# A change to a kernel

A Trainium2 kernel in Tile. Each change is traced through the code before it is run; then its result is given, and at the end why.

## The inputs

From the reference program:

~~~python
D_MODEL = 1024
BATCH = 1
SEQ = 512
DEPTH = 2
DEC_BATCH = 1
DEC_SEQ = 32
PAST_LEN = 256
CHUNK = 64
Q_BLOCK = 128
MIX_WIDTH = D_MODEL
FOX_HEADS = 8
FOX_HEAD_DIM = MIX_WIDTH // 2 // FOX_HEADS
FOX_WIDTH = FOX_HEADS * FOX_HEAD_DIM
MLA_HEADS = 4
MLA_NOPE_DIM = 128
MLA_ROPE_DIM = 64
MLA_V_DIM = MIX_WIDTH // 2 // MLA_HEADS
MLA_WIDTH = MLA_HEADS * MLA_V_DIM
MLA_Q_RANK = 256
MLA_KV_RANK = 128
ROPE_THETA = 10000.0
N_MEM = 256
X_HEADS = 4
X_HEAD_DIM = D_MODEL // X_HEADS
D_FF = 4 * D_MODEL
EPS = 1e-6
FORGET_BIAS = 2.0
IN_SPLITS = [FOX_WIDTH, 2 * FOX_WIDTH, 3 * FOX_WIDTH, 3 * FOX_WIDTH + FOX_HEADS,
             3 * FOX_WIDTH + FOX_HEADS + MLA_Q_RANK,
             3 * FOX_WIDTH + FOX_HEADS + MLA_Q_RANK + MLA_KV_RANK]
IN_COLS = 3 * FOX_WIDTH + FOX_HEADS + MLA_Q_RANK + MLA_KV_RANK + MLA_ROPE_DIM
kernel_name = "hybrid_fox_mla_streaming_encoder_step"
~~~

The reference program's inputs, by name, type and shape:

~~~text
x_prompt: float32 [1, 512, 1024]
x_sample: float32 [1, 32, 1024]
mem_prompt: float32 [1, 256, 1024]
cache_fox_k: float32 [2, 1, 256, 8, 64]
cache_fox_v: float32 [2, 1, 256, 8, 64]
cache_fox_logf: float32 [2, 1, 256, 8]
cache_mla_ckv: float32 [2, 1, 256, 128]
cache_mla_krope: float32 [2, 1, 256, 64]
cache_mem_k: float32 [2, 1, 256, 4, 256]
cache_mem_v: float32 [2, 1, 256, 4, 256]
norm_mix: float32 [2, 1024]
w_in: float32 [2, 1024, 1992]
b_forget: float32 [2, 8]
mla_q_norm: float32 [2, 256]
w_uq: float32 [2, 256, 768]
mla_kv_norm: float32 [2, 128]
w_ukv: float32 [2, 128, 1024]
w_out: float32 [2, 1024, 1024]
norm_cross: float32 [2, 1024]
norm_mem: float32 [2, 1024]
w_xq: float32 [2, 1024, 1024]
w_mk: float32 [2, 1024, 1024]
w_mv: float32 [2, 1024, 1024]
w_xo: float32 [2, 1024, 1024]
norm_mlp: float32 [2, 1024]
w_up: float32 [2, 1024, 4096]
w_down: float32 [2, 4096, 1024]
norm_final: float32 [1024]
~~~

## The kernel

This version passes the check below. Parts that the changes do not touch are left out, as marked.

~~~python
from contextlib import ExitStack
import numpy as np
import concourse.bass as bass
import concourse.tile as tile
from concourse import mybir
F32 = mybir.dt.float32
F32R = mybir.dt.float32r
BF16 = mybir.dt.bfloat16
AF = mybir.ActivationFunctionType
ALU = mybir.AluOpType
AX = mybir.AxisListType
L = 2
# ... lines 13 to 15 left out
NT = NP + NS
PAST = 256
HALF = NT // 2
# ... lines 19 to 24 left out
G_MIX, G_CROSS, G_MEM, G_MLP, G_FIN = 0, 16, 32, 48, 64
# ... lines 26 to 28 left out
GATE = slice(64, 96)
def halves(ap):
    return ap.rearrange("p (a b) -> p a b", a=2)
class Program:
    def __init__(self, ctx, tc, io):
        self.ctx, self.tc, self.nc, self.io = ctx, tc, tc.nc, io
        self.order = []
        self.raw = {}
# ... lines 37 to 39 left out
    def setup(self):
# ... lines 41 to 45 left out
        self.tp = ctx.enter_context(tc.tile_pool(name="tp", bufs=5))
        self.rp = ctx.enter_context(tc.tile_pool(name="rp", bufs=2))
# ... lines 48 to 69 left out
    def open_mixers(self, l):
# ... lines 71 to 77 left out
        self.mla_ctx, p = self.pool(f"mla{l}", "right")
# ... lines 79 to 111 left out
    def late_loads(self):
# ... lines 113 to 117 left out
        self.mask_f = self.t_tile("maskf")
        nc.sync.dma_start(out=self.mask_f[:, :288], in_=io["masks"])
    def late_constants(self):
# ... lines 121 to 123 left out
    def load_weights(self, upto):
        while self.n_loaded <= min(upto, len(self.order) - 1):
# ... lines 126 to 128 left out
            t = self.wraw.tile([128, 1024], F32, tag="raw", name="raw")
            self.nc.sync.dma_start(out=t[:, :n], in_=ap)
            self.raw[i] = t
            self.n_loaded += 1
    def split_piece(self, i, j):
        nc = self.nc
        self.load_weights(i)
        _, pieces, spare = self.order[i]
        out = self.split.setdefault(i, [None] * len(pieces))
        if out[j] is not None:
            return
        off, n = sum(pieces[:j]), pieces[j]
        if spare:
# ... lines 142 to 145 left out
        r = self.raw[i][:, off:off + n]
        nc.scalar.copy(h[:, :n], r)
# ... lines 148 to 150 left out
        if None not in out:
            self.raw.pop(i)
            self.n_split += 1
            self.load_weights(self.n_split + 1)
    def split_weights(self, upto, part=None):
        upto = min(upto, len(self.order) - 1)
        while self.n_split <= upto:
            i = self.n_split
            for j in range(len(self.order[i][1])):
                if part is not None and i == upto and j >= part:
                    return
                self.split_piece(i, j)
    def add_weights(self, ap, pieces, spare=False):
        self.order.append((ap, pieces, spare))
        return len(self.order) - 1
    def mm3(self, outs, wh, wl, ah, al, cols, start, stop):
        nc = self.nc
        trio = ((wl, ah), (wh, ah), (wh, al))
        for n, (w, a) in enumerate(trio):
            for o, (c0, c1) in zip(outs, cols):
                nc.tensor.matmul(o, w, a[:, c0:c1], start=start and n == 0, stop=stop and n == 2)
    def dense(self, ap, m, ah, al, evac, ntok=NT, kt=KT, ahead=1, spare=False, turns=False):
        per = 512 // m if m == 128 else kt // 2
        idx = self.add_weights(ap, [per * m] * (kt // per), spare)
        cols = [(0, HALF), (HALF, NT)] if ntok == NT else [(0, ntok)]
        st = {}
        def step(k, part=range(2)):
            if k == 0 and part[0] == 0:
                if ahead:
                    self.split_weights(idx)
                st["w"] = self.split[idx]
                if spare:
                    st["ps"] = [self.ps_t.tile([128, 512], F32, tag="pt", name="pds") for _ in range(2)]
                else:
                    st["ps"] = self.ps_d.tile([128, 2, 512], F32, tag="d", name="pd")
            if ahead and k in (1, 4):
# ... lines 187 to 189 left out
            outs = [(st["ps"][j][:m] if spare else st["ps"][:m, j])[:, :c1 - c0] for j, (c0, c1) in enumerate(cols)
                    if j in part]
            self.mm3(outs, h[:, o:o + m], lo[:, o:o + m], ah(k), al(k), [c for j, c in enumerate(cols) if j in part],
# ... lines 193 to 195 left out
        if turns:
            steps = []
            for j in range(2):
                steps += [(0.35, lambda k=k, j=j: step(k, [j])) for k in range(kt)]
                steps += [(0, lambda j=j: evac(j, st["ps"]))]
            return steps
        cost = 0.7 if ntok == NT else 0.33
        return [(cost, lambda k=k: step(k)) for k in range(kt)] + [(0, lambda: evac(st["ps"]))]
    def rsqrt(self, out, acc, scale, eps_col, eps, cols=((0, HALF), (HALF, NT))):
        nc = self.nc
        parts = []
        for c0, c1 in cols:
            ps = self.ps_s.tile([128, 512], F32, tag="s", name="pn")
            nc.tensor.matmul(ps[:, :c1 - c0], self.ones, acc[:, c0:c1], start=True, stop=True)
            parts.append((ps[:, :c1 - c0], slice(c0, c1)))
        n = cols[-1][1]
        l = self.t_tile("lt")
        for ps, c in parts:
            nc.scalar.activation(l[:, c], ps, AF.Ln, bias=self.eps[:, eps_col:eps_col + 1], scale=scale)
        nc.scalar.activation(out[:, :n], l[:, :n], AF.Exp, scale=-0.5)
        for ps, c in parts:
            nc.vector.scalar_tensor_tensor(l[:, c], ps, eps / scale, out[:, c], ALU.add, ALU.mult)
        nc.vector.scalar_tensor_tensor(l[:, :n], l[:, :n], -0.5 * scale, out[:, :n], ALU.mult, ALU.mult)
        nc.vector.scalar_tensor_tensor(out[:, :n], l[:, :n], 1.5, out[:, :n], ALU.add, ALU.mult)
    def split_x(self, k, goff):
# ... lines 221 to 223 left out
        nc.scalar.activation(self.Ah[:, k], x, AF.Copy, scale=g)
        nc.vector.scalar_tensor_tensor(self.Al[:, k], x, g, self.Ah[:, k].bitcast(F32), ALU.mult, ALU.subtract)
    def prep(self, k, goff):
        self.split_x(k, goff)
        self.square(k)
    def square(self, k):
# ... lines 230 to 234 left out
        else:
            sq = self.tp.tile([128, NT], F32, tag="t", name="sq")
            nc.scalar.activation(sq, x, AF.Square)
            nc.gpsimd.tensor_tensor(self.acc, self.acc, sq, ALU.add)
    def norm(self):
        self.R = self.rp.tile([128, NT], F32, tag="r", name="R")
        self.rsqrt(self.R, self.acc, 1.0 / D, 0, EPS)
    def softmax(self, ps, rows, n, P):
        nc = self.nc
        nm = self.sm.tile([128, 1], F32, tag="nm", name="nm")
        nc.vector.tensor_reduce(nm[:rows], ps[:rows, :n], AX.X, ALU.max, negate=True)
        ss = self.sm.tile([128, 1], F32, tag="ss", name="ss")
        nc.scalar.activation(P[:rows, :n], ps[:rows, :n], AF.Exp, bias=nm[:rows], accum_out=ss[:rows])
        return P, rows, n, ss
    def scale(self, P, rows, n, ss):
        nc = self.nc
        ri = self.sm.tile([128, 1], F32, tag="ri", name="ri")
        nc.vector.reciprocal(ri[:rows], ss[:rows])
        nc.vector.tensor_scalar(P[:rows, :n], P[:rows, :n], ri[:rows], None, ALU.mult)
# ... lines 254 to 256 left out
    def put_mixed(self, kt, cols, ps, rows=slice(0, 128)):
        nc = self.nc
        nc.scalar.copy(self.Bh[rows, kt, cols], ps)
        nc.vector.tensor_tensor(self.Bl[rows, kt, cols], ps, self.Bh[rows, kt, cols].bitcast(F32), ALU.subtract)
    def transposed(self, P, i, PT):
# ... lines 262 to 266 left out
        nc.scalar.copy(PT[:, 0:n, i * 128:(i + 1) * 128], pt[:, 0:n])
# ... lines 268 to 272 left out
    def sample_transposed(self, P, rows):
# ... lines 274 to 276 left out
        nc.tensor.transpose(pt[:32, 0, :rows], P[:rows, 0:32], self.ident[:rows, :rows])
        for j in range(2):
            nc.tensor.transpose(pt[:, 1 + j, :rows], P[:rows, 32 + j * 128:160 + j * 128], self.ident[:rows, :rows])
        v = PTs[:, :3 * rows].rearrange("p (b r) -> p b r", b=3)
        nc.scalar.copy(v[:32, 0], pt[:32, 0, :rows])
        nc.vector.tensor_copy(v[:, 1:3], pt[:, 1:3, :rows])
        return v
    def fox(self, l, pair, F):
        nc = self.nc
        st = {}
        units = []
        for hh in range(2):
            for i in range(4):
                def first(hh=hh, i=i):
# ... lines 291 to 293 left out
                    for m, (q, k, r) in enumerate(((self.Q1, self.K1, 96), (self.Q2, self.K2, 128))):
# ... lines 295 to 297 left out
                def mid(hh=hh, i=i):
                    st[hh, i] = self.scale(*st[hh, i])
# ... lines 300 to 303 left out
                units.append([first, mid, second, []])
        def last():
            pv = self.ps_t.tile([128, 512], F32, tag="pt", name="pv")
            blocks = [list(self.pv_blocks(st["PT", hh])) for hh in range(2)]
# ... lines 308 to 311 left out
            self.put_mixed(pair, slice(0, 512), pv)
# ... lines 313 to 321 left out
        def smid():
            st["s"] = self.scale(*st["s"])
        def ssecond():
            st["sT"] = self.sample_transposed(st.pop("s"), 64)
        def slast():
# ... lines 327 to 332 left out
            self.put_mixed(pair, slice(NP, NT), o)
        units.append([sfirst, smid, ssecond, [slast]])
        return units
    def mla(self, l, pair, F):
        nc = self.nc
        st = {}
        units = []
        for hh in range(2):
            for i in range(4):
                def first(hh=hh, i=i):
# ... lines 343 to 345 left out
                    for m, (q, r) in enumerate(((self.Qr1, 128), (self.Qr2, 64))):
# ... lines 347 to 350 left out
                def mid(hh=hh, i=i):
                    st[hh, i] = self.scale(*st[hh, i])
# ... lines 353 to 356 left out
                def last(hh=hh):
# ... lines 358 to 360 left out
                    self.put_mixed(4 + 2 * pair + hh, slice(0, 512), pv)
                units.append([first, mid, second, [last] if i == 3 else []])
        def sfirst():
            ps = self.ps_s.tile([128, 512], F32, tag="s", name="Ss")
            for hh in range(2):
                r = slice(64 * hh, 64 * hh + 64)
# ... lines 367 to 370 left out
        def smid():
            st["s"] = self.scale(*st["s"])
        def ssecond():
            st["sT"] = self.sample_transposed(st.pop("s"), 64)
        def slast():
# ... lines 376 to 380 left out
                                     start=b == 0, stop=b == 2)
            kt = 4 + 2 * pair
            ob = o[:, 0:2, :32]
            nc.scalar.copy(self.Bh[:, kt:kt + 2, NP:NT], ob)
            nc.vector.tensor_tensor(self.Bl[:, kt:kt + 2, NP:NT], ob, self.Bh[:, kt:kt + 2, NP:NT].bitcast(F32), ALU.subtract)
        units.append([sfirst, smid, ssecond, [slast]])
        return units
    def cross(self, l, h, F):
        nc = self.nc
        st = {}
        units = []
        for i in range(4):
            def first(i=i):
                ps = self.ps_s.tile([128, 512], F32, tag="s", name="S")
                for k in range(2):
                    qh, ql = [x[:, i * 128:(i + 1) * 128] for x in F["q", h, k]]
                    kh, kl = self.KMh[:, 2 * h + k], self.KMl[:, 2 * h + k]
                    for m, (a, b) in enumerate(((ql, kh), (qh, kh), (qh, kl))):
                        nc.tensor.matmul(ps[:, :256], a, b, start=k == 0 and m == 0, stop=k == 1 and m == 2)
                st[i] = self.softmax(ps, 128, 256, self.p_tile())
            def mid(i=i):
                st[i] = self.scale(*st[i])
            def second(i=i):
                if i == 0:
                    st["PT"] = [self.cross_pool.tile([128, 2, 512], F32R, tag=n, name=n, bufs=2) for n in ("PTh", "PTl")]
                P = st.pop(i)
                pt = self.ps_t.tile([128, 4, 128], F32, tag="pt", name="pt")
                for j in range(2):
                    nc.tensor.transpose(pt[:, j], P[:, j * 128:(j + 1) * 128], self.ident)
                ph, pl = [x[:, :, i * 128:(i + 1) * 128] for x in st["PT"]]
                nc.scalar.copy(ph, pt[:, 0:2])
                nc.vector.tensor_tensor(pl, pt[:, 0:2], ph.bitcast(F32), ALU.subtract)
            units.append([first, mid, second, []])
        def last(m):
            pv = self.ps_t.tile([128, 512], F32, tag="pt", name="pv")
            for j in range(2):
                c = slice(h * 256 + m * 128, h * 256 + (m + 1) * 128)
                vh, vl = self.VMh[:, j, c], self.VMl[:, j, c]
                ph, pl = [x[:, j] for x in st["PT"]]
                for n, (a, b) in enumerate(((vl, ph), (vh, ph), (vh, pl))):
                    nc.tensor.matmul(pv, a, b, start=j == 0 and n == 0, stop=j == 1 and n == 2)
            self.put_mixed(2 * h + m, slice(0, 512), pv)
        units[-1][3] = [lambda: last(0), lambda: last(1)]
        if h % 2 == 1:
            def sfirst():
                ps = self.ps_s.tile([128, 512], F32, tag="s", name="Ss")
                for hh in range(2):
                    for k in range(2):
                        nc.tensor.matmul(ps[32 * hh:32 * hh + 32, :256], F["qs", h - 1 + hh, k],
                                         F["ck", h - 1 + hh][:, k * 256:(k + 1) * 256], start=k == 0, stop=k == 1)
                st["s"] = self.softmax(ps, 64, 256, self.p_tile())
            def smid():
                st["s"] = self.scale(*st["s"])
            def ssecond():
                P = st.pop("s")
                pt = self.ps_t.tile([128, 4, 128], F32, tag="pt", name="pts")
                PTs = self.pp.tile([128, 192], F32, tag="pts", name="PTs", bufs=1)
                for j in range(2):
                    nc.tensor.transpose(pt[:, j, :64], P[:64, j * 128:(j + 1) * 128], self.ident[:64, :64])
                v = PTs[:, :128].rearrange("p (b r) -> p b r", b=2)
                nc.scalar.copy(v, pt[:, 0:2, :64])
                st["sT"] = v
            def slast():
                o = self.ps_t.tile([128, 4, 128], F32, tag="pt", name="os")
                for hh in range(2):
                    for m in range(2):
                        for j in range(2):
                            c = j * 256 + m * 128
                            nc.tensor.matmul(o[:, 2 * hh + m, :32], F["cv", h - 1 + hh][:, c:c + 128],
                                             st["sT"][:, j, 32 * hh:32 * hh + 32], start=j == 0, stop=j == 1)
                kt = 2 * (h - 1)
                ob = o[:, :, :32]
                nc.scalar.copy(self.Bh[:, kt:kt + 4, NP:NT], ob)
                nc.vector.tensor_tensor(self.Bl[:, kt:kt + 4, NP:NT], ob,
                                        self.Bh[:, kt:kt + 4, NP:NT].bitcast(F32), ALU.subtract)
            units.insert(4 if h == 1 else 0, [sfirst, smid, ssecond, [slast]])
# ... lines 457 to 467 stand in the diff
    def rope(self, t, rows, out):
        nc = self.nc
        n = rows // 32
        sw = self.tp.tile([128, NT], F32, tag="t", name="sw")
        for b in range(n):
            s = b ^ 1
# ... lines 474 to 489 stand in the diff
        nc.sync.dma_start(out=LF[f, NT:NK], in_=io["c_logf"][l])
        a, e = self.CC[:, 0:NT], self.qn[0]
        nc.vector.tensor_scalar(a[f], st["kr"][f], self.g[f, G_BF + l:G_BF + l + 1], None, ALU.add)
        nc.vector.scalar_tensor_tensor(e[f], a[f], -1.0, a[f], ALU.mult, ALU.min)
        nc.scalar.activation(e[f], e[f], AF.Exp)
        nc.scalar.activation(e[f], e[f], AF.Ln, bias=1.0)
    def gate_sums(self, l, st):
        nc, io = self.nc, self.io
        LF, C, f = self.Kn[0], self.Kn[1], GATE
        nc.vector.scalar_tensor_tensor(LF[f, 0:NT], self.CC[f, 0:NT], 0.0, self.qn[0][f], ALU.min, ALU.subtract)
        nc.sync.dma_start(out=io["o_lf"][l], in_=LF[64:72, 0:NT])
        nc.vector.tensor_tensor_scan(C[f, 0:NP], LF[f, 0:NP], LF[f, 0:NP], 0.0, ALU.add, ALU.bypass)
        nc.vector.tensor_tensor_scan(C[f, NT:NK], LF[f, NT:NK], LF[f, NT:NK], 0.0, ALU.add, ALU.bypass)
        nc.vector.tensor_tensor_scan(C[f, NP:NT], LF[f, NP:NT], LF[f, NP:NT], C[f, NK - 1:NK], ALU.add, ALU.bypass)
        for c, h in ((slice(0, NP), self.Qr1[0]), (slice(NP, NK), self.Qr1[1])):
            h = h[f, :c.stop - c.start]
            nc.scalar.copy(h, C[f, c])
            nc.vector.tensor_scalar(self.CC[f, c], h.bitcast(F32), self.c[f, C_SIGN:C_SIGN + 1], None, ALU.mult)
            nc.vector.scalar_tensor_tensor(self.CC[f, c], C[f, c], self.c[f, C_LO:C_LO + 1], self.CC[f, c],
                                           ALU.mult, ALU.add)
    def rotary_key(self, l, st):
        self.rope(st["kr"], 64, st["kr"][0:64])
        for r in range(2):
            self.nc.sync.dma_start(out=self.KRs[64 * r:64 * r + 64, NS:], in_=self.io["c_kr"][l])
    def split_kr(self, l, st):
        nc, kr = self.nc, st.pop("kr")
        nc.sync.dma_start(out=self.io["o_kr"][l], in_=kr[0:64])
        nc.sync.dma_start(out=self.KRs[0:64, 0:NS], in_=kr[0:64, NP:NT])
        nc.sync.dma_start(out=self.KRs[64:128, 0:NS], in_=kr[0:64, NP:NT])
        nc.scalar.copy(self.KR1[0:64], kr[0:64, 0:NP])
        nc.vector.tensor_tensor(self.KR1[64:128], kr[0:64, 0:NP], self.KR1[0:64].bitcast(F32), ALU.subtract)
    def gate_rows(self, pair, keys):
        f = GATE
        a, b = (C_KA, C_KC) if keys else (C_QA, C_QC)
        for hh in range(2):
            parts = ((self.K1, 0, NP), (self.Ks, NP, NK)) if keys else ((self.Q1, 0, NP), (self.Qs, NP, NT))
            h = 2 * pair + hh
            for out, c0, c1 in parts:
                self.nc.gpsimd.tensor_scalar(out[hh][f], self.CC[f, c0:c1], self.c[f, a:a + 1],
                                             self.c[f, b + h:b + h + 1], ALU.mult, ALU.add)
    def evac_fox_k(self, l, pair, ps):
        nc, io = self.nc, self.io
        t = self.t_tile("kt")
        self.scaled(t, ps, self.R, slice(0, 128))
        nc.sync.dma_start(out=io["o_fk"][l, 2 * pair:2 * pair + 2].rearrange("h d t -> (h d) t"), in_=t)
        for hh in range(2):
            h, r = 2 * pair + hh, slice(64 * hh, 64 * hh + 64)
            K1, K2, Ks = self.K1[hh], self.K2[hh], self.Ks[hh]
            nc.sync.dma_start(out=Ks[0:64, NS:], in_=io["c_fk"][l, h])
            nc.scalar.copy(K1[0:64], t[r, 0:NP])
            nc.vector.tensor_copy(K2[64:128], t[r, 0:NP])
            nc.vector.tensor_tensor(K2[0:64], t[r, 0:NP], (K2[64:128] if hh else K1[0:64]).bitcast(F32), ALU.subtract)
            nc.scalar.copy(Ks[0:64, 0:NS], t[r, NP:NT])
    def evac_fox_q(self, l, pair, ps):
        nc = self.nc
        for hh in range(2):
            h = 2 * pair + hh
            Q1, Q2, Qs = self.Q1[hh], self.Q2[hh], self.Qs[hh]
            t = self.t_tile("qt")
            self.scaled(t[0:64], ps, self.R, slice(64 * hh, 64 * hh + 64), 0.125)
            nc.scalar.copy(Q1[0:64], t[0:64, 0:NP])
            nc.scalar.copy(Q2[0:64], t[0:64, 0:NP])
            nc.vector.tensor_tensor(Q2[64:128], t[0:64, 0:NP], Q1[0:64].bitcast(F32), ALU.subtract)
            nc.scalar.copy(Qs[0:64], t[0:64, NP:NT])
    def evac_fox_v(self, l, pair, F, ps):
        nc, io = self.nc, self.io
        t = self.t_tile("vt")
        self.scaled(t, ps, self.R, slice(0, 128))
        nc.sync.dma_start(out=io["o_fv"][l, pair], in_=t)
        V = self.fox_pool.tile([128, 7, 128], F32, tag="v", name="V", bufs=2)
        nc.sync.dma_start(out=V[:, 5:7], in_=io["c_fv"][l, pair])
        F["v"], F["vt"] = V, t
    def turn_fox_v(self, F):
        nc = self.nc
        V, t = F["v"], F.pop("vt")
        pt = self.ps_t.tile([128, 4, 128], F32, tag="pt", name="ptv")
        for j in range(4):
            nc.tensor.transpose(pt[:, j], t[:, j * 128:(j + 1) * 128], self.ident)
        nc.scalar.copy(V[:, 0:4], pt)
        pt2 = self.ps_t.tile([128, 512], F32, tag="pt", name="ptv2")
        nc.tensor.transpose(pt2[:32, :128], t[:, NP:NT], self.ident)
        nc.vector.tensor_copy(V[:32, 4], pt2[:32, :128])
    def evac_cq(self, l, j, st, ps):
        nc = self.nc
# ... lines 574 to 581 stand in the diff
        if j == 0:
            st["sq"] = self.t_tile("cqs")
            nc.scalar.activation(st["sq"], t, AF.Square)
        else:
            nc.scalar.activation(t, t, AF.Square)
            nc.gpsimd.tensor_tensor(st["sq"], st["sq"], t, ALU.add)
    def norm_cq(self, st):
        st["Rq"] = self.rp.tile([128, NT], F32, tag="r", name="Rq")
        self.rsqrt(st["Rq"], st["sq"], 0.75, 1, 192.0 * EPS)
    def evac_ckv(self, st, ps):
        t = st["ckv"] = self.t_tile("ckv")
        self.scaled(t, ps, self.R, slice(0, 128))
        self.nc.scalar.activation(self.qn[1], t, AF.Square)
    def norm_ckv(self, st):
        st["Rk"] = self.t_tile("Rk")
        self.rsqrt(st["Rk"], self.qn[1], 1.0 / 128, 0, EPS)
    def split_ckv(self, l, st):
        nc, t, past = self.nc, st.pop("ckv"), st.pop("past")
        nc.vector.scalar_tensor_tensor(t, t, self.g[:, G_KV + l:G_KV + l + 1], st.pop("Rk"), ALU.mult, ALU.mult)
        nc.sync.dma_start(out=self.io["o_ckv"][l], in_=t)
        for blk, c, x in ((2, slice(0, NP), t[:, 0:NP]), (3, slice(0, NS), t[:, NP:NT]),
                          (3, slice(NS, NK - NP), past[:, :PAST])):
            nc.scalar.copy(self.Bh[:, blk, c], x)
            nc.vector.tensor_tensor(self.Bl[:, blk, c], x, self.Bh[:, blk, c].bitcast(F32), ALU.subtract)
    def uq_job(self, l, pair, F, st):
        idx = self.add_weights(self.io["w_uq"][l, pair], [384, 384])
        def step(m):
            self.split_weights(idx + m // 2, None if m == 0 else 1)
            ps = self.ps_d.tile([128, 2, 512], F32, tag="d", name="pd")
            cols = [(0, HALF), (HALF, NT)]
            outs = [ps[:, j, :HALF] for j in range(2)]
            for k in range(2):
                h, lo = self.split[idx][k]
                c = slice(m * 128, (m + 1) * 128)
                self.mm3(outs, h[:, c], lo[:, c], self.Bh[:, 6 + k], self.Bl[:, 6 + k], cols, k == 0, k == 1)
            if m:
                self.scaled(self.qn[m - 1], ps, st["Rq"], slice(0, 128))
            else:
                t = F["qr"] = self.t_tile("qr")
                self.scaled(t, ps, st["Rq"], slice(0, 128))
                self.rope(t, 128, t)
            if m == 2:
                self.split.pop(idx)
        return [(1.4, lambda m=m: step(m)) for m in range(3)]
    def split_qr(self, F):
        nc, t = self.nc, F.pop("qr")
        for hh in range(2):
            r = slice(64 * hh, 64 * hh + 64)
            Q1, Q2 = self.Qr1[hh], self.Qr2[hh]
            nc.scalar.copy(Q1[0:64], t[r, 0:NP])
            nc.vector.tensor_copy(Q1[64:128], t[r, 0:NP])
            nc.vector.tensor_tensor(Q2[0:64], t[r, 0:NP], Q1[r].bitcast(F32), ALU.subtract)
        nc.scalar.copy(self.qrs, t[:, NP:NT])
    def ukv_job(self, l, pair, F, st):
        idx = self.add_weights(self.io["w_ukv"][l, pair], [512])
        nc = self.nc
        toks = [(2, 0, 128), (2, 128, 256), (2, 256, 384), (2, 384, 512), (3, 0, NS), (3, NS, NS + 128), (3, NS + 128, NK - NP)]
        def kstep(hh):
            self.split_weights(idx + hh, 1)
            (h, lo), = self.split[idx]
            c = slice(hh * 128, (hh + 1) * 128)
            ps = self.ps_d.tile([128, 2, 512], F32, tag="d", name="pd")
            for j, n in enumerate((NP, NK - NP)):
                self.mm3([ps[:, j, :n]], h[:, c], lo[:, c], self.Bh[:, 2 + j], self.Bl[:, 2 + j], [(0, n)], True, True)
            nc.scalar.copy(self.Kn[hh][:, :NP], ps[:, 0, :NP])
            nc.vector.tensor_copy(self.Kn[hh][:, NP:], ps[:, 1, :NK - NP])
        def vstep(tt):
            (h, lo), = self.split[idx]
            if tt == 0:
                F["v"] = [self.mla_pool.tile([128, 7, 128], F32, tag="v", name="V", bufs=2) for _ in range(2)]
            ps = self.ps_d.tile([128, 2, 512], F32, tag="d", name="pd")
            for j in range(2):
                if tt + j >= 7:
                    break
                b, c0, c1 = toks[tt + j]
                o = ps[:c1 - c0, j, :256]
                trio = ((self.Bl, h), (self.Bh, h), (self.Bh, lo))
                for n, (a, w) in enumerate(trio):
                    nc.tensor.matmul(o, a[:, b, c0:c1], w[:, 256:512], start=n == 0, stop=n == 2)
            for hh in range(2):
                eng = nc.scalar.copy if hh == 0 else nc.vector.tensor_copy
                if tt == 4:
                    eng(F["v"][hh][:32, 4], ps[:32, 0, hh * 128:(hh + 1) * 128])
                    eng(F["v"][hh][:, 5], ps[:, 1, hh * 128:(hh + 1) * 128])
                elif tt == 6:
                    eng(F["v"][hh][:, 6], ps[:, 0, hh * 128:(hh + 1) * 128])
                else:
                    eng(F["v"][hh][:, tt:tt + 2], ps[:, :, hh * 128:(hh + 1) * 128])
            if tt == 2:
                self.split_weights(idx + 1)
            if tt == 6:
                self.split.pop(idx)
        return [(1.0, lambda: kstep(0)), (1.0, lambda: kstep(1))] + [(0.65, lambda tt=tt: vstep(tt)) for tt in (0, 2, 4, 6)]
    def mem_load(self, c):
        self.mt[c] = self.t_tile("mem", 512)
        self.nc.sync.dma_start(out=self.mt[c], in_=self.io["memT"][:, 2 * c:2 * c + 2].rearrange("p a t -> p (a t)"))
    def mem_prep(self, l, k):
# ... lines 679 to 682 left out
        nc.scalar.activation(self.Ah[:, k, :NMEM], m, AF.Copy, scale=g)
        nc.vector.scalar_tensor_tensor(self.Al[:, k, :NMEM], m, g, self.Ah[:, k, :NMEM].bitcast(F32),
                                       ALU.mult, ALU.subtract)
    def mem_square(self, k):
# ... lines 687 to 690 left out
        else:
            nc.scalar.activation(m, m, AF.Square)
            nc.gpsimd.tensor_tensor(self.Rm, self.Rm, m, ALU.add)
    def mem_norm(self):
        self.rsqrt(self.Rm, self.Rm, 1.0 / D, 0, EPS, ((0, NMEM),))
    def evac_mk(self, l, m, ps):
        nc, io = self.nc, self.io
        t = self.t_tile("mk", NMEM)
        nc.vector.tensor_tensor(t, ps[:, 0, :NMEM], self.Rm, ALU.mult)
        nc.sync.dma_start(out=io["o_mk"][l, m], in_=t)
        nc.scalar.copy(self.KMh[:, m], t)
        nc.vector.tensor_tensor(self.KMl[:, m], t, self.KMh[:, m].bitcast(F32), ALU.subtract)
    def evac_mv(self, l, m, ps):
        nc, io = self.nc, self.io
        t = self.mvt = self.t_tile("mv", NMEM)
        nc.vector.tensor_tensor(t, ps[:, 0, :NMEM], self.Rm, ALU.mult)
        nc.sync.dma_start(out=io["o_mv"][l, m], in_=t)
    def turn_mv(self, m):
# ... lines 709 to 713 left out
        nc.scalar.copy(vh, pt[:, 0:2])
        nc.vector.tensor_tensor(vl, pt[:, 0:2], vh.bitcast(F32), ALU.subtract)
    def evac_xq(self, l, m, F, ps):
        nc, io, p = self.nc, self.io, self.cross_pool
        t = self.t_tile("xq")
        self.scaled(t, ps, self.R, slice(0, 128), 0.0625)
        h, k = divmod(m, 2)
        qh, ql = F["q", h, k] = [p.tile([128, NP], F32R, tag="q", name=n, bufs=8) for n in ("qh", "ql")]
        nc.scalar.copy(qh, t[:, :NP])
# ... lines 723 to 731 left out
    def evac_x(self, m, goff, ps):
        nc = self.nc
        x = halves(self.X[:, m])
        nc.vector.tensor_tensor(x, ps[:, :, :HALF], x, ALU.add)
        if goff is None:
# ... lines 737 to 742 left out
    def finish(self, j, ps):
        nc = self.nc
        c, m = slice(j * HALF, (j + 1) * HALF), KT - 1
        x = self.X[:, m, c]
        nc.vector.tensor_tensor(x, ps[:, j, :HALF], x, ALU.add)
        self.sq[j] = self.t_tile("sqf", HALF)
        nc.scalar.activation(self.sq[j], x, AF.Square)
        nc.vector.tensor_tensor(self.sq[j], self.sq[j], self.acc[:, c], ALU.add)
        nc.scalar.mul(x, x, self.g[:, G_FIN + m:G_FIN + m + 1])
    def final_norm(self, j):
        nc = self.nc
        c = slice(j * HALF, (j + 1) * HALF)
        R = self.rp.tile([128, NT], F32, tag="r", name="R")
        self.rsqrt(R, self.sq[j], 1.0 / D, 0, EPS, ((0, HALF),))
        o = self.io["o_y"].rearrange("k p t -> p k t")
        for k0, n, eng in ((0, 2, 0), (2, 2, 1), (4, 2, 1), (6, 2, 1)) if j == 0 else (
                (6, 1, 1), (0, 2, 0), (2, 2, 0), (7, 1, 1), (4, 2, 0)):
            for k in range(k0, k0 + n):
                e = nc.gpsimd if eng else nc.vector
                e.tensor_tensor(self.X[:, k, c], self.X[:, k, c], R[:, :HALF], ALU.mult)
            nc.sync.dma_start(out=o[:, k0:k0 + n, c], in_=self.X[:, k0:k0 + n, c])
    def evac_up(self, j, ps):
        nc = self.nc
        t = self.t_tile("up")
        nc.vector.scalar_tensor_tensor(halves(t), ps[:, :, :HALF], 0.0, halves(self.R), ALU.max, ALU.mult)
        nc.scalar.activation(self.Bh[:, j], t, AF.Square)
        nc.gpsimd.tensor_tensor(t, t, t, ALU.mult)
        self.up[j] = t
    def rest_up(self, j):
        self.nc.vector.tensor_tensor(self.Bl[:, j], self.up.pop(j), self.Bh[:, j].bitcast(F32), ALU.subtract)
    def then(self, steps):
        for c, f in steps:
            self.D.append((c, f))
            self.now += c
    def stream(self, groups, end):
        units, t = [], []
        for us, t0, t1 in groups:
            d = (t1 - t0) / len(us)
            for n, u in enumerate(us):
                units.append(u)
                t.append((t0 + (n + 0.5) * d, d))
        for _ in range(3):
            t.append((t[-1][0] + t[-1][1], t[-1][1]))
        N = len(units)
        for n, (at, d) in enumerate(t):
            if n < N:
                self.events.append((at, units[n][0]))
            if 1 <= n < N + 1:
                self.events.append((at, units[n - 1][1]))
            if 2 <= n < N + 2:
                self.events.append((at + 0.35 * d, units[n - 2][2]))
            for k, f in enumerate(units[n - 3][3] if n >= 3 else []):
                self.events.append((at + (0.5 + 0.45 * k) * d, f))
        assert self.events[-1][0] <= end
    def opening(self, jobs):
        def do(f, *a):
            self.then([(0, lambda: f(*a))])
        def mm(*steps):
            for j, k in steps:
                self.then(jobs[j][k:k + 1])
        do(self.split_x, 0, G_MIX)
        do(self.split_piece, 0, 0)
        mm((0, 0))
        do(self.split_piece, 0, 1)
        do(self.late_loads)
        for k in range(1, 6):
            do(self.split_x, k, G_MIX)
            if k < 5:
                do(self.square, k - 1)
            mm((0, k))
            if k == 1:
                do(self.split_piece, 1, 0)
                mm((1, 0))
            mm((1, k))
            if k == 3:
                do(self.split_piece, 1, 1)
            if k == 4:
                do(self.split_piece, 2, 0)
# ... lines 821 to 839 stand in the diff
        B = (lambda k: self.Bh[:, k], lambda k: self.Bl[:, k])
        Am = (lambda k: self.Ah[:, k, :NMEM], lambda k: self.Al[:, k, :NMEM])
        self.D, self.events, self.now, self.up, self.sq, self.mt = [], [], 0.0, {}, {}, {}
        def bind(f, *a):
            return lambda ps: f(*a, ps)
        def at(steps, n, f, *a):
            return steps[:n] + [(0, lambda: f(*a))] + steps[n:]
        def behind(j0, j1, f, n0, n1):
            return j0[:n0] + [(0, f)] + j0[n0:-1], j1[:n1] + [j0[-1]] + j1[n1:]
        for l in range(L):
            st = {}
            fox = [{} for _ in range(4)]
            mla = [{} for _ in range(2)]
            def win(m, evac, cols=128, **kw):
                src = io["w_tkf"][l] if m is None else io["w_in"][l, m]
                return self.dense(src, cols, *A, evac, **kw)
            def foxjobs(p):
                def rows(j, keys):
                    return j + [(0, lambda: self.gate_rows(p, keys))] if p else j
                def k():
                    return rows(win(p, bind(self.evac_fox_k, l, p)), True)
                def q():
                    return rows(win(4 + p, bind(self.evac_fox_q, l, p)), False)
                def v():
# ... lines 864 to 877 stand in the diff
                tkf, cq[0] = behind(tkf, cq[0], self.norm, 7, 2)
# ... lines 879 to 888 stand in the diff
            u0 = at(self.uq_job(l, 0, mla[0], st), 2, self.turn_fox_v, fox[0])
# ... lines 890 to 905 stand in the diff
            t4 = self.now
            self.then(f3[0])
            self.then(at(f3[1], 3, self.turn_fox_v, fox[3]))
            for c in range(3):
                self.then([(0, lambda c=c: self.mem_load(c))])
            for k, (c, f) in enumerate(f3[2]):
                self.then([(c, f)])
                if k < KT:
                    self.then([(0, lambda l=l, k=k: self.mem_prep(l, k))])
                    if l == 0 and k > 0:
                        self.then([(0, lambda k=k: self.mem_square(k - 1))])
                if k == 3:
                    self.then([(0, lambda: self.mem_load(3))])
            t5 = self.now
            self.then([(0, lambda l=l: self.open_mem(l))])
            if l == 0:
                self.then([(0, lambda: self.mem_square(7))])
            mem = [self.dense(io["w_mk"][l, m], 128, *Am, bind(self.evac_mk, l, m), NMEM) for m in range(8)]
            mem += [self.dense(io["w_mv"][l, m], 128, *Am, bind(self.evac_mv, l, m), NMEM) for m in range(8)]
            for m in range(7):
                mem[9 + m] = at(mem[9 + m], 4, self.turn_mv, m)
            if l == 0:
                mem[0], mem[1] = behind(mem[0], mem[1], self.mem_norm, 7, 2)
            for j in mem:
                self.then(j)
            self.stream([(self.fox(l, 0, fox[0]), t0, t1), (self.mla(l, 0, mla[0]), t1, t2),
                         (self.fox(l, 1, fox[1]), t2, t3), (self.mla(l, 1, mla[1]), t3, t4),
                         (self.fox(l, 2, fox[2]), t4, t4 + 10.5), (self.fox(l, 3, fox[3]), t5 + 3, t5 + 25)], self.now)
            self.then([(0, lambda l=l: self.open_cross(l))])
            wo = [self.dense(io["w_out"][l, m], 128, *B, bind(self.evac_x, m, G_CROSS + 8 * l)) for m in range(8)]
            wo[0] = at(wo[0], 3, self.turn_mv, 7)
            for j in wo:
                self.then(j)
            X = {}
            xq = [self.dense(io["w_xq"][l, m], 128, *A, bind(self.evac_xq, l, m, X)) for m in range(8)]
            xq[0], xq[1] = behind(xq[0], xq[1], self.norm, 7, 2)
            t = []
            for m, j in enumerate(xq):
                self.then(j)
                if m % 2 == 1:
                    t.append(self.now)
            xo = [self.dense(io["w_xo"][l, m], 128, *B, bind(self.evac_x, m, G_MLP + 8 * l), ahead=int(m != 1))
                  for m in range(8)]
            xo2 = len(self.order) - 6
            self.then(xo[0][:4] + xo[1][:4] + xo[0][4:6] + xo[1][4:6])
            t.append(self.now)
            self.then(at(xo[0][6:], 3, self.split_weights, xo2) + xo[1][6:])
            self.then([(0, self.close_cross)])
            for j in xo[2:]:
                self.then(j)
            t[4] = t[3] + (t[4] - t[3]) * 5 / 8.6
            self.stream([(self.cross(l, h, X), t[h] + (1.5 if h < 3 else 0.7), t[h + 1] + (1 if h < 2 else 0))
                         for h in range(4)], t[3] + 8.4)
            goff = G_MIX + 8 if l == 0 else G_FIN
            for grp in range(4):
                up = [self.dense(io["w_up"][l, 8 * grp + j], 128, *A, bind(self.evac_up, j)) for j in range(8)]
                if grp == 0:
                    up[0], up[1] = behind(up[0], up[1], self.norm, 7, 2)
                fin = [l == L - 1 and grp == 3 and m == KT - 1 for m in range(8)]
                down = [self.dense(io["w_down"][l, grp, m], 128, *B, self.finish if fin[m] else
                                   bind(self.evac_x, m, goff if grp == 3 else None), turns=fin[m]) for m in range(8)]
                jobs = up + down
                for j in range(8):
                    jobs[j + 1] = at(jobs[j + 1], 5 if grp == 0 and j == 0 else 3, self.rest_up, j)
                if fin[-1]:
                    jobs[-1] = at(jobs[-1], KT + 6, self.final_norm, 0) + [(0, lambda: self.final_norm(1))]
                for j in jobs:
                    self.then(j)
    def run(self):
        nc, io = self.nc, self.io
        self.setup()
        self.build()
        self.first_loads()
        events = sorted(self.events, key=lambda e: e[0])
        now, e = 0.0, 0
        for c, step in self.D:
            step()
            now += c
            while e < len(events) and events[e][0] <= now:
# ... lines 985 to 990 left out
def _blocks(w):
    l, kk, mm = w.shape
    return w.reshape(l, kk // 128, 128, mm // 128, 128).transpose(0, 3, 2, 1, 4).reshape(l, mm // 128, 128, kk)
def _layout(a):
# ... lines 995 to 1002 left out
    tkf = np.concatenate([w[:, :, 1928:1992]] + [w[:, :, 1536:1544]] * 4, 2)
    o["w_tkf"] = tkf.reshape(L, KT, 128, 96).transpose(0, 2, 1, 3).reshape(L, 128, KT * 96)
# ... lines 1005 to 1058 left out
def kernel(**inputs):
# ... lines 1060 to 1064 left out
    for name, a in arrays.items():
        io[name] = nc.dram_tensor(name, a.shape, mybir.dt.from_np(a.dtype), kind="ExternalInput").ap()
    for name, shape in _OUTS.items():
        io[name] = nc.dram_tensor(name, shape, F32, kind="ExternalOutput").ap()
# ... lines 1069 to 1072 left out
    def tokens(a, *shape):
        a = np.swapaxes(a, -1, -2)
        return [np.ascontiguousarray(a[..., s, :]).reshape(shape[0], 1, n, *shape[1:])
                for s, n in ((slice(0, NP), NP), (slice(NP, NT), NS))]
# ... lines 1077 to 1086 left out
~~~

## The check

Each version is built for the chip and then run in the instruction-level simulator with its race detector on. The run must end, and the outputs must be finite and agree with the reference within bounds. A version can fail by a data race, a semaphore race, a deadlock, NaN or inf, wrong values, a read of memory that it has not written, or a refusal by the build. The simulator fills memory that was never written with NaN and refuses most reads of bytes that still belong to an earlier tile. Tile gives a tile its slot at its first write; tiles of one tag take their slots in the order in which the code first writes them, while other ready work may be reordered; a deadlock over slots is found when the kernel is built. The race detector takes semaphore waits and drains, with what follows from them, as order. Queue order serves between TensorE's matmuls and transposes, except in the row-tile case below; on another engine it does not order a compute instruction's write after an earlier compute instruction's read, whatever the distance. It also counts as data races, when nothing orders them, two engines on one PSUM bank and 32-partition quadrant, reads included; two matmuls from different row tiles of one tiling mode into one bank and quadrant; and two Pool instructions in which different Q7 cores both read or both write the same 16 partitions, the cores being counted from each operand's start partition. A wait on an engine's compute instruction covers its earlier compute instructions. Most reads of SBUF or PSUM bytes last written under another tensor's name are refused, padding included.

## Change 1, to the kernel above

~~~diff
--- before.py
+++ after.py
@@ -457,11 +457,7 @@
         return units
     def scaled(self, out, ps, R, rows, scale=None):
         nc = self.nc
-        if isinstance(ps, list):
-            for j, p in enumerate(ps):
-                c = slice(j * HALF, (j + 1) * HALF)
-                nc.vector.tensor_tensor(out[:, c], p[rows, :HALF], R[rows, c], ALU.mult)
-        elif scale is None:
+        if scale is None:
             nc.vector.tensor_tensor(halves(out), ps[rows, :, :HALF], halves(R[rows]), ALU.mult)
         else:
             nc.vector.scalar_tensor_tensor(halves(out), ps[rows, :, :HALF], scale, halves(R[rows]), ALU.mult, ALU.mult)
@@ -474,16 +470,30 @@
             nc.scalar.copy(sw[32 * b:32 * b + 32], t[32 * s:32 * s + 32])
         cs = self.tp.tile([128, NT], F32, tag="t", name="cs")
         nc.sync.dma_start(out=cs[:rows], in_=self.io["cos"][:rows])
-        nc.gpsimd.tensor_tensor(t[:rows], t[:rows], cs[:rows], ALU.mult)
+        nc.vector.tensor_tensor(t[:rows], t[:rows], cs[:rows], ALU.mult)
         sn = self.tp.tile([128, NT], F32, tag="t", name="sn")
         nc.sync.dma_start(out=sn[:rows], in_=self.io["sin"][:rows])
         nc.gpsimd.tensor_tensor(sw[:rows], sw[:rows], sn[:rows], ALU.mult)
-        nc.gpsimd.tensor_tensor(out, t[:rows], sw[:rows], ALU.add)
+        nc.vector.tensor_tensor(out, t[:rows], sw[:rows], ALU.add)
     def t_tile(self, name, n=NT, dt=F32):
         return self.tp.tile([128, n], dt, tag="t", name=name)
+    def copy_out(self, ps):
+        t = self.t_tile("raw")
+        if isinstance(ps, list):
+            for j, p in enumerate(ps):
+                self.nc.scalar.copy(t[:, j * HALF:(j + 1) * HALF], p[:, :HALF])
+        else:
+            self.nc.scalar.copy(halves(t), ps[:, :, :HALF])
+        return t
+    def take(self, x, rows):
+        if len(x.shape) == 2:
+            self.nc.vector.tensor_tensor(x[:rows], x[:rows], self.R[:rows], ALU.mult)
+            return x
+        t = self.t_tile("z")
+        self.scaled(t[:rows], x, self.R, slice(0, rows))
+        return t
     def evac_tkf(self, st, ps):
-        st["kr"] = self.t_tile("kr")
-        self.scaled(st["kr"][:96], ps, self.R, slice(0, 96))
+        st["kr"] = self.take(ps, 96)
     def gate(self, l, st):
         nc, io = self.nc, self.io
         LF, f = self.Kn[0], GATE
@@ -574,8 +584,7 @@
         if j == 0:
             st["past"] = self.p_tile()
             nc.sync.dma_start(out=st["past"][:, :PAST], in_=self.io["c_ckv"][l])
-        t = self.t_tile("cq")
-        self.scaled(t, ps, self.R, slice(0, 128))
+        t = self.take(ps, 128)
         g = self.g[:, G_Q + 2 * l + j:G_Q + 2 * l + j + 1]
         nc.scalar.activation(self.Bh[:, 6 + j], t, AF.Copy, scale=g)
         nc.vector.scalar_tensor_tensor(self.Bl[:, 6 + j], t, g, self.Bh[:, 6 + j].bitcast(F32), ALU.mult, ALU.subtract)
@@ -821,19 +830,15 @@
                 mm((2, 0), (2, 1), (2, 2), (2, 3))
                 do(self.split_piece, 2, 1)
                 do(self.square, 4)
+        for k in (6, 7):
+            do(self.split_x, k, G_MIX)
         for k in (5, 6, 7):
-            if k > 5:
-                do(self.split_x, k, G_MIX)
             do(self.square, k)
-        mm((2, 4), (2, 5))
-        do(self.norm)
-        mm((0, 6), (0, 7))
+        mm((2, 4), (2, 5), (0, 6), (0, 7))
         do(self.split_weights, 3)
-        self.then(jobs[0][-1:])
-        mm((1, 6), (1, 7))
-        self.then(jobs[1][-1:])
-        mm((2, 6), (2, 7))
-        self.then(jobs[2][-1:])
+        for j in range(3):
+            mm(*((j, 6), (j, 7))[2 * (j == 0):])
+            self.then(jobs[j][-1:])
     def build(self):
         io = self.io
         A = (lambda k: self.Ah[:, k], lambda k: self.Al[:, k])
@@ -864,14 +869,18 @@
                     return win(8 + p, bind(self.evac_fox_v, l, p, fox[p]))
                 return [f() for f in ((k, q, v) if p < 3 else (v, q, k))]
             self.then([(0, lambda l=l: self.open_mixers(l))])
-            first = dict(ahead=0) if l == 0 else {}
-            tkf = win(None, bind(self.evac_tkf, st), 96, **first)
-            cq = [win(12 + j, bind(self.evac_cq, l, j, st), **first, spare=l == 0 and j == 1) for j in range(2)]
+            evac = [bind(self.evac_tkf, st), bind(self.evac_cq, l, 0, st), bind(self.evac_cq, l, 1, st)]
+            first, raw, take = {}, [], evac
+            if l == 0:
+                first, take = dict(ahead=0), [lambda ps: raw.append(self.copy_out(ps))] * 3
+            tkf = win(None, take[0], 96, **first)
+            cq = [win(12 + j, take[1 + j], **first, spare=l == 0 and j == 1) for j in range(2)]
             ckv = win(14, bind(self.evac_ckv, st))
             f0 = foxjobs(0)
             if l == 0:
                 self.opening([tkf] + cq)
-                self.then([(0, self.late_constants)])
+                self.then([(0, self.late_constants), (0, self.norm)])
+                self.then([(0, lambda f=f, j=j: f(raw[j])) for j, f in enumerate(evac)])
                 tkf, cq = [], []
                 ckv = at(ckv, 3, self.gate, l, st)
             else:
@@ -879,10 +888,10 @@
                 cq[1] = at(cq[1], 4, self.gate, l, st)
             f0[0] = at(f0[0], 5, self.norm_cq, st)
             f0[1] = at(f0[1], 2, self.gate_sums, l, st)
-            f0[2] = at(f0[2], 7, self.split_ckv, l, st)
-            f0[2] = at(f0[2], 3, self.norm_ckv, st)
+            f0[2] = at(f0[2], 3, self.split_ckv, l, st)
             f0[2] = at(f0[2], 1, self.gate_rows, 0, False)
             f0[2] = at(f0[2], 0, self.gate_rows, 0, True)
+            f0[1] = at(f0[1], 6, self.norm_ckv, st)
             f0[1] = at(f0[1], 5, self.rotary_key, l, st)
             for j in [tkf] + cq + [ckv] + f0:
                 self.then(j)
@@ -890,16 +899,20 @@
             u0 = at(u0, 1, self.split_kr, l, st)
             t0 = self.now
             self.then(u0)
-            self.then(at(self.ukv_job(l, 0, mla[0], st), 5, self.split_qr, mla[0]))
-            t1 = self.now + 2
-            for j in foxjobs(1):
+            self.then(self.ukv_job(l, 0, mla[0], st))
+            t1 = self.now + 2.5
+            f1 = foxjobs(1)
+            f1[0] = at(f1[0], 2, self.split_qr, mla[0])
+            for j in f1:
                 self.then(j)
             u1 = at(self.uq_job(l, 1, mla[1], st), 2, self.turn_fox_v, fox[1])
             t2 = self.now
             self.then(u1)
-            self.then(at(self.ukv_job(l, 1, mla[1], st), 5, self.split_qr, mla[1]))
-            t3 = self.now + 2
-            for j in foxjobs(2):
+            self.then(self.ukv_job(l, 1, mla[1], st))
+            t3 = self.now + 2.5
+            f2 = foxjobs(2)
+            f2[0] = at(f2[0], 2, self.split_qr, mla[1])
+            for j in f2:
                 self.then(j)
             f3 = foxjobs(3)
             f3[0] = at(f3[0], 3, self.turn_fox_v, fox[2])
~~~

### Trace

1. The hunks in order.
   - `scaled` loses its branch for a list `ps`.
   - `rope` moves one multiply and the final add from Pool to Vector. New `copy_out` (tag "t", name "raw") and `take` appear, and `evac_tkf` uses `take`.
   - `evac_cq` uses `take`.
   - `opening` issues both `split_x`, then three squares, drops `norm`, and puts the evacuations in a loop.
   - `build` for `l == 0` evacuates with `copy_out`. The real evacuations run afterwards on `raw[j]`, following `norm`.
   - `norm_ckv` moves into `f0[1]` and `split_ckv` moves from 7 to 3.
   - `split_qr` moves from the `ukv` job into `f1[0]`/`f2[0]`, and t1 and t3 grow by 0.5.

2. Does anything still pass a list to `scaled`? Only the `spare` job does, and it has `spare=l==0 and j == 1`. At l=0 its evacuation is `copy_out`, which handles `isinstance(ps, list)`. At l=1 `spare` is False and `ps` is `[128, 2, 512]`. Closed.

3. Does `take` pick the right branch? At l=0 `x` is `raw[j]`, a `[128, NT]` tile with two dims, so it is scaled in place by `self.R`. At l=1 the PSUM tile has three dims, so a "z" tile is written. The three list entries are one lambda that appends, and the opening calls `jobs[0][-1:]`, `jobs[1][-1:]`, `jobs[2][-1:]` in that order. So `raw[0]` is tkf, `raw[1]` cq0 and `raw[2]` cq1, in line with `evac`.

4. Opening loop: for j=0 the slice is `[2:]`, so no matmul steps, which is right because (0,6),(0,7) were issued just before. For j=1 and j=2 steps 6 and 7 run, after (2,4),(2,5). Every job gets k=0..7 once. `split_x` 6 and 7 precede those matmuls. `norm` follows all squares.

5. Which PSUM bytes does `copy_out` read, and who wrote them? First trip, tkf: `win(None, take[0], 96, **first)` makes `dense` run with m=96. It allocates `st["ps"] = self.ps_d.tile([128, 2, 512], ...)`, and its outputs are `st["ps"][:m, j]` cut to `[:, :c1 - c0]`. That is partitions 0 to 95 of columns 0:HALF in each half. The evacuation then runs `self.nc.scalar.copy(halves(t), ps[:, :, :HALF])`, which covers partitions 0 to 127.

6. Does anything write partitions 96 to 127 of that tile? The stationary slice is `h[:, o:o + m]`, 96 columns, so a matmul's output has 96 partitions. The Trainium skill's PSUM page says a first matmul acts on the quadrants it writes, and that inactive partitions of a written quadrant keep their data. 96 is exactly three quadrants, so the fourth is neither written nor marked. Even bit-setting by quadrant would leave the data there untouched. No memset of `pd` is printed in `dense`, in `opening` or around the call; two lines inside `step` are left out, but they stand under `if ahead and k in (1, 4):` and tkf has `ahead=0`. The tail of the `mm3` call is also unseen, yet it completes a call whose outputs are already fixed at `[:m]`.

7. Was this covered before? The old code was `self.scaled(st["kr"][:96], ps, self.R, slice(0, 96))`, which read only 96 rows. The new `copy_out` takes no row count. The later `take(ps, 96)` reads only `x[:96]` of the SBUF copy, so the 32 bad rows never reach an output, but the Scalar copy itself reads them. If the bank is fresh, the bytes are never-written NaN; if set-up code used the bank, they belong to an earlier tile's name. Either way the read is refused. This is a certain fault on any schedule.

8. The other two trips: cq0 has m=128, and cq1 is a list of two banks with `[:m]` = 128 rows and 0:HALF columns each. Both reads are fully written.

9. Do five "t" slots hold? After the copies raw0..raw2 are live, `lt` in `norm` is the fourth, and `cqs` the fifth once `lt` is free. After evac_cq j=1 only kr and cqs remain. In `f0[1]` the order is s0, s1, gate_sums, s2, s3, rotary_key, s4, norm_ckv. The rope holds kr, ckv, sw, cs and then sn, five in all. `norm_ckv` then holds kr, ckv, Rk, lt. `evac_fox_q` adds two qt to kr, ckv, Rk, again five. At u0 step 0 kr, vt, qr, sw and cs are live; sn is the sixth, but cs is released by the multiply written before sn. No cycle.

10. `split_qr` late: it runs after two 0.7 steps, at 1.4 past the old end, while the first mla unit is issued after t1 = now + 2.5. So Qr1, Qr2 and qrs are written first. For pair 1, mla pair 0's `first` and `sfirst` events precede t2, before the overwrite.

11. `split_ckv` at 3 in `f0[2]` comes after `norm_ckv` in `f0[1]`, so `st["Rk"]` exists, and `past` was loaded in evac_cq j=0. Its Bh blocks 2 and 3 are read in the `ukv` jobs, later. `qn[1]` is next written by the `uq` job, after that.

12. `rope` on Vector: both SBUF inputs start at partition 0, the same quadrant, and all are fp32. Legal. Tile supplies the waits with Pool's `sw` multiply.

13. Weighing: the slot order, the move of `split_qr` and the engine change in `rope` all close. The 128-row copy of a PSUM tile with 96 written rows does not. It is met on the first evacuation of layer 0 and does not depend on timing. NaN would be the symptom if the read were let through, but the read comes first. The forecast is a refused read of unwritten memory.

Verdict before the run: it reads memory that it has not written, or goes out of bounds (chance of passing: 6 in 100).

### Result

The version read memory that it had not written, or went out of bounds.

~~~text
RuntimeError: Attempt to read data for psum tensor pd_147 (id: 1) accessed memory that's partially uninitialized
~~~

## Trying a fix

Steps 5 to 7 found this fault: the partially uninitialized tensor `pd_147` fits tkf's accumulator, 96 written rows read as 128 by `copy_out`. A repair can pass each job's row count to the copy; cq0 and cq1 keep 128.

~~~diff
--- before.py
+++ after.py
@@ -478,11 +478,11 @@
     def t_tile(self, name, n=NT, dt=F32):
         return self.tp.tile([128, n], dt, tag="t", name=name)
-    def copy_out(self, ps):
+    def copy_out(self, ps, rows):
         t = self.t_tile("raw")
         if isinstance(ps, list):
             for j, p in enumerate(ps):
-                self.nc.scalar.copy(t[:, j * HALF:(j + 1) * HALF], p[:, :HALF])
+                self.nc.scalar.copy(t[:rows, j * HALF:(j + 1) * HALF], p[:rows, :HALF])
         else:
-            self.nc.scalar.copy(halves(t), ps[:, :, :HALF])
+            self.nc.scalar.copy(halves(t[:rows]), ps[:rows, :, :HALF])
         return t
     def take(self, x, rows):
@@ -873,5 +873,5 @@
             first, raw, take = {}, [], evac
             if l == 0:
-                first, take = dict(ahead=0), [lambda ps: raw.append(self.copy_out(ps))] * 3
+                first, take = dict(ahead=0), [lambda ps, n=n: raw.append(self.copy_out(ps, n)) for n in (96, 128, 128)]
             tkf = win(None, take[0], 96, **first)
             cq = [win(12 + j, take[1 + j], **first, spare=l == 0 and j == 1) for j in range(2)]
~~~

The first copy now reads partitions 0 to 95, all written by the matmuls, and `take(ps, 96)` reads only those rows of the copy. Rows 96 to 127 of `raw[0]` stay unwritten, but the later printed uses of `kr` stop at row 95. The tile count is unchanged. What remains is a fault hidden behind this early stop, for instance in the moved `split_qr`. Chance of passing: 85 in 100.

The patched version passed the check.

The run confirms that the 96-row copy ends the refused read, and that no second fault shows in the simulator; the patched version was not run on a chip. The patch cures the fault: the unwritten rows are no longer read. It gives up no overlap and no part of the change. In the list branch `rows` is 128, so those cuts change nothing. The "t" slot order and the moved `split_qr` passed together with the rest and were not tested alone.

## Why change 1 failed

The deciding rule is the checker's, shown in the message: a PSUM read must cover written bytes only. Before the change the old evacuation's `slice(0, 96)` kept to it.

On a chip only the checker's objection remains: the Trainium skill's PSUM page has bytes a matmul does not write keep their old data. Those values would land in rows 96 to 127 of the `raw` tile, and `take(ps, 96)`, `GATE` and `kr[0:64]` never use them. No chip run was made.

The trace in hindsight. Steps 5 and 6 decided it. Step 6 misreads a gap: "two lines inside `step` are left out, but they stand under `if ahead and k in (1, 4):`". Three lines are left out there, and `h`, `lo` and `o`, bound in no printed line of `step`, are used next even with `ahead=0`, so not all three stand under that test. Its claim of no memset there rested partly on that guess; the message settles it. Step 9's "`cqs` the fifth once `lt` is free" is miscounted: raw0 to raw2 and `lt` make four, so `cqs` is the fifth with `lt` still held; with `lt` free it is the fourth. Step 9 also leaves out `maskf`, which `late_loads` puts in tag "t" during the opening; the lines of `late_constants`, which may read it last, are not printed. The patched version built and passed, so no slot deadlock arose. Step 7's open choice is settled: uninitialised memory, not an earlier tile's.

To carry over. When a shared copy helper replaces evacuations that each named their own row range, compare its partition range with the m of every matmul job that feeds it; one narrower job makes the full-height PSUM read touch unwritten rows.
